# Load-metered pacing of the side generators: counting Vector and Scalar engine work and delaying background steps through the mixer phase

A Trainium2 kernel in Tile, reviewed for correctness before it was run.

## The reference

~~~python
import math
import jax
import jax.numpy as jnp
from jax import lax
import numpy as np
D_MODEL = 2048
BATCH = 1
SEQ = 256
DEPTH = 1
DEC_BATCH = 1
DEC_SEQ = 32
PAST_LEN = 256
CHUNK = 64
MIX_WIDTH = D_MODEL // 2
SB_HEADS = 8
SB_HEAD_DIM = MIX_WIDTH // SB_HEADS
SB_BLOCK = 128
LRU_WIDTH = MIX_WIDTH
LRU_BLOCKS = 8
LRU_BLOCK_DIM = LRU_WIDTH // LRU_BLOCKS
LRU_CONV = 4
LRU_C = 8.0
SSD_INNER = MIX_WIDTH
SSD_HEAD_DIM = 64
SSD_HEADS = SSD_INNER // SSD_HEAD_DIM
SSD_GROUPS = 2
SSD_STATE = 128
SSD_CONV = 4
SSD_CONV_DIM = SSD_INNER + 2 * SSD_GROUPS * SSD_STATE
N_BRANCH = 3
N_MEM = 256
XA_HEADS = 4
XA_HEAD_DIM = D_MODEL // XA_HEADS
D_FF = 5632
FFN_CONV = 3
NORM_EPS = 1e-6
IN_SIZES = (MIX_WIDTH, MIX_WIDTH, MIX_WIDTH, LRU_WIDTH, LRU_WIDTH, SSD_INNER, SSD_CONV_DIM, SSD_HEADS, N_BRANCH * D_MODEL)
IN_COLS = sum(IN_SIZES)
IN_SPLITS = tuple(int(s) for s in np.cumsum(IN_SIZES)[:-1])
kernel_name = 'hybrid_stickbreak_rglru_ssd_streaming_step'
def rmsnorm(x, g):
    xf = x.astype(jnp.float32)
    y = xf * lax.rsqrt(jnp.mean(xf * xf, axis=-1, keepdims=True) + NORM_EPS)
    return (y * g.astype(jnp.float32)).astype(x.dtype)
def causal_dwconv(x, buf, w, b):
    K = w.shape[0]
    L = x.shape[1]
    xp = jnp.concatenate([buf.astype(x.dtype), x], axis=1)
    y = b
    for k in range(K):
        y = y + w[k] * xp[:, k:k + L]
    return y, xp[:, L:]
def sb_attend_block(qb, qpos, k, v, kpos):
    z = jnp.einsum('bqhd,bshd->bhqs', qb, k).astype(jnp.float32) * (SB_HEAD_DIM ** -0.5)
    valid = kpos[None, :] < qpos[:, None]
    lneg = jnp.where(valid, jax.nn.log_sigmoid(-z), 0.0)
    after = lax.cumsum(lneg, axis=3, reverse=True) - lneg
    w = jnp.where(valid, jnp.exp(jax.nn.log_sigmoid(z) + after), 0.0)
    return jnp.einsum('bhqs,bshd->bqhd', w.astype(v.dtype), v)
def stick_breaking(q, k, v, q_offset):
    B, L, H, D = q.shape
    kpos = jnp.arange(k.shape[1])
    qpos = q_offset + jnp.arange(L)
    if L <= SB_BLOCK or L % SB_BLOCK:
        return sb_attend_block(q, qpos, k, v, kpos)
    nb = L // SB_BLOCK
    qb = jnp.moveaxis(q.reshape(B, nb, SB_BLOCK, H, D), 1, 0)
    pb = qpos.reshape(nb, SB_BLOCK)
    out = lax.map(lambda a: sb_attend_block(a[0], a[1], k, v, kpos), (qb, pb))
    return jnp.moveaxis(out, 0, 1).reshape(B, L, H, D)
def rg_lru(xc, h0, wa, ba, wx, bx, lam):
    B, L, W = xc.shape
    f32 = jnp.float32
    xf = xc.astype(f32)
    xblk = xf.reshape(B, L, LRU_BLOCKS, LRU_BLOCK_DIM)
    r = jax.nn.sigmoid(jnp.einsum('blnk,nkj->blnj', xblk, wa.astype(f32)).reshape(B, L, W) + ba.astype(f32))
    i = jax.nn.sigmoid(jnp.einsum('blnk,nkj->blnj', xblk, wx.astype(f32)).reshape(B, L, W) + bx.astype(f32))
    log_a = LRU_C * r * jax.nn.log_sigmoid(lam.astype(f32))
    a = jnp.exp(log_a)
    u = jnp.sqrt(-jnp.expm1(2.0 * log_a)) * (i * xf)
    u = u.at[:, 0].add(a[:, 0] * h0.astype(f32))
    def comb(e1, e2):
        a1, b1 = e1
        a2, b2 = e2
        return a1 * a2, a2 * b1 + b2
    _, h = lax.associative_scan(comb, (a, u), axis=1)
    return h.astype(xc.dtype), h[:, -1]
def ssd_chunked(x, dt, a, bm, cm, h0):
    b, L, H, P = x.shape
    G, N = bm.shape[2], bm.shape[3]
    E = H // G
    Q = math.gcd(L, CHUNK)
    nc = L // Q
    f32 = jnp.float32
    xc = x.astype(f32).reshape(b, nc, Q, G, E, P)
    dtc = dt.astype(f32).reshape(b, nc, Q, G, E)
    bc = bm.astype(f32).reshape(b, nc, Q, G, N)
    cc = cm.astype(f32).reshape(b, nc, Q, G, N)
    cum = jnp.cumsum(dtc * a.reshape(G, E), axis=2)
    seg = cum[:, :, :, None] - cum[:, :, None, :]
    causal = jnp.tril(jnp.ones((Q, Q), dtype=bool))[:, :, None, None]
    decay = jnp.exp(jnp.where(causal, seg, -jnp.inf))
    cb = jnp.einsum('bctgn,bcsgn->bctsg', cc, bc)
    y_intra = jnp.einsum('bctsge,bcsgep->bctgep', cb[..., None] * decay * dtc[:, :, None], xc)
    decay_end = jnp.exp(cum[:, :, -1:] - cum)
    s_chunk = jnp.einsum('bcsgn,bcsgep->bcgepn', bc, (decay_end * dtc)[..., None] * xc)
    chunk_decay = jnp.exp(cum[:, :, -1])
    def step(h, inp):
        s_c, d_c = inp
        return h * d_c[..., None, None] + s_c, h
    h_last, h_in = lax.scan(step, h0.astype(f32).reshape(b, G, E, P, N),
                            (jnp.moveaxis(s_chunk, 1, 0), jnp.moveaxis(chunk_decay, 1, 0)))
    h_in = jnp.moveaxis(h_in, 0, 1)
    y_inter = jnp.einsum('bctgn,bcgepn->bctgep', cc, h_in) * jnp.exp(cum)[..., None]
    y = (y_intra + y_inter).reshape(b, L, H, P)
    return y.astype(x.dtype), h_last.reshape(b, H, P, N)
def hybrid_mixer(xn, past_k, past_v, lru_buf, lru_h0, ssd_buf, ssd_h0, lp):
    B, L, _ = xn.shape
    proj = xn @ lp['w_in']
    q, k, v, lx, lg, z, xbc, dt, gate_logits = jnp.split(proj, IN_SPLITS, axis=-1)
    q = q.reshape(B, L, SB_HEADS, SB_HEAD_DIM)
    k = k.reshape(B, L, SB_HEADS, SB_HEAD_DIM)
    v = v.reshape(B, L, SB_HEADS, SB_HEAD_DIM)
    P = past_k.shape[1]
    k_all = jnp.concatenate([past_k.astype(k.dtype), k], axis=1)
    v_all = jnp.concatenate([past_v.astype(v.dtype), v], axis=1)
    o_a = stick_breaking(q, k_all, v_all, P).reshape(B, L, MIX_WIDTH)
    lx_c, lru_buf_new = causal_dwconv(lx, lru_buf, lp['lru_conv_w'], lp['lru_conv_b'])
    h, lru_h = rg_lru(lx_c, lru_h0, lp['lru_wa'], lp['lru_ba'], lp['lru_wx'], lp['lru_bx'], lp['lru_lam'])
    o_b = h * jax.nn.gelu(lg)
    xbc_c, ssd_buf_new = causal_dwconv(xbc, ssd_buf, lp['ssd_conv_w'], lp['ssd_conv_b'])
    xbc_c = jax.nn.silu(xbc_c)
    xs, bm, cm = jnp.split(xbc_c, (SSD_INNER, SSD_INNER + SSD_GROUPS * SSD_STATE), axis=-1)
    dts = jax.nn.softplus(dt.astype(jnp.float32) + lp['ssd_dt_bias'].astype(jnp.float32))
    a = -jnp.exp(lp['ssd_a_log'].astype(jnp.float32))
    xh = xs.reshape(B, L, SSD_HEADS, SSD_HEAD_DIM)
    y, ssd_h = ssd_chunked(xh, dts, a, bm.reshape(B, L, SSD_GROUPS, SSD_STATE),
                           cm.reshape(B, L, SSD_GROUPS, SSD_STATE), ssd_h0)
    y = y + lp['ssd_d'][:, None] * xh
    yg = (y.reshape(B, L, SSD_INNER) * jax.nn.silu(z)).reshape(B, L, SSD_GROUPS, SSD_INNER // SSD_GROUPS)
    o_c = rmsnorm(yg, lp['ssd_norm'].reshape(SSD_GROUPS, SSD_INNER // SSD_GROUPS)).reshape(B, L, SSD_INNER)
    branches = jnp.stack([o_a, o_b, o_c], axis=2)
    gates = jax.nn.sigmoid(gate_logits.reshape(B, L, N_BRANCH, D_MODEL))
    merged = jnp.sum(jnp.einsum('blnk,nkd->blnd', branches, lp['w_branch']) * gates, axis=2)
    return merged @ lp['w_out'], (k, v, lru_buf_new, lru_h, ssd_buf_new, ssd_h)
def mem_kv(mem, g, wk, wv):
    B, M, _ = mem.shape
    mn = rmsnorm(mem, g)
    return ((mn @ wk).reshape(B, M, XA_HEADS, XA_HEAD_DIM), (mn @ wv).reshape(B, M, XA_HEADS, XA_HEAD_DIM))
def cross_attn(xn, mk, mv, wq, wo):
    B, L, _ = xn.shape
    q = (xn @ wq).reshape(B, L, XA_HEADS, XA_HEAD_DIM)
    s = jnp.einsum('blhd,bmhd->bhlm', q, mk.astype(q.dtype)).astype(jnp.float32) * (XA_HEAD_DIM ** -0.5)
    p = jax.nn.softmax(s, axis=-1).astype(q.dtype)
    o = jnp.einsum('bhlm,bmhd->blhd', p, mv.astype(q.dtype)).reshape(B, L, D_MODEL)
    return o @ wo
def conv_ffn(xn, buf, w_up, cw, cb, w_down):
    u, buf_new = causal_dwconv(xn @ w_up, buf, cw, cb)
    g, v = jnp.split(u, 2, axis=-1)
    return (jax.nn.silu(g) * v) @ w_down, buf_new
def trunk_layer(x, mk, mv, past_k, past_v, lru_buf, lru_h, ssd_buf, ssd_h, ffn_buf, lp):
    m, st = hybrid_mixer(rmsnorm(x, lp['norm_mix']), past_k, past_v, lru_buf, lru_h, ssd_buf, ssd_h, lp)
    h = x + m
    h = h + cross_attn(rmsnorm(h, lp['norm_xattn']), mk, mv, lp['w_xq'], lp['w_xo'])
    f, ffn_new = conv_ffn(rmsnorm(h, lp['norm_ffn']), ffn_buf, lp['w_up'], lp['ffn_conv_w'], lp['ffn_conv_b'], lp['w_down'])
    return h + f, st + (ffn_new,)
def setup_inputs(seed: int = 0) -> dict:
    key = jax.random.key(seed)
    ks = iter(jax.random.split(key, 64))
    def nrm(shape, scale):
        return jax.random.normal(next(ks), shape, jnp.float32) * scale
    def gain(shape):
        return 1.0 + nrm(shape, 0.02)
    def unif(shape, lo, hi):
        return jax.random.uniform(next(ks), shape, jnp.float32, lo, hi)
    dt0 = jnp.exp(unif((DEPTH, SSD_HEADS), math.log(1e-3), math.log(1e-1)))
    a_base = unif((DEPTH, LRU_WIDTH), 0.9, 0.999) ** (1.0 / LRU_C)
    a_log = jnp.log(unif((DEPTH, SSD_HEADS), 1.0, 16.0))
    return {
        'x_prompt': nrm((BATCH, SEQ, D_MODEL), 1.0),
        'x_sample': nrm((DEC_BATCH, DEC_SEQ, D_MODEL), 1.0),
        'mem_prompt': nrm((BATCH, N_MEM, D_MODEL), 1.0),
        'cache_sb_k': nrm((DEPTH, DEC_BATCH, PAST_LEN, SB_HEADS, SB_HEAD_DIM), 1.0),
        'cache_sb_v': nrm((DEPTH, DEC_BATCH, PAST_LEN, SB_HEADS, SB_HEAD_DIM), 1.0),
        'cache_mem_k': nrm((DEPTH, DEC_BATCH, N_MEM, XA_HEADS, XA_HEAD_DIM), 1.0),
        'cache_mem_v': nrm((DEPTH, DEC_BATCH, N_MEM, XA_HEADS, XA_HEAD_DIM), 1.0),
        'state_lru_conv': nrm((DEPTH, DEC_BATCH, LRU_CONV - 1, LRU_WIDTH), 1.0),
        'state_lru_h': nrm((DEPTH, DEC_BATCH, LRU_WIDTH), 0.5),
        'state_ssd_conv': nrm((DEPTH, DEC_BATCH, SSD_CONV - 1, SSD_CONV_DIM), 1.0),
        'state_ssd': nrm((DEPTH, DEC_BATCH, SSD_HEADS, SSD_HEAD_DIM, SSD_STATE), 0.1),
        'state_ffn_conv': nrm((DEPTH, DEC_BATCH, FFN_CONV - 1, 2 * D_FF), 1.0),
        'norm_mix': gain((DEPTH, D_MODEL)),
        'w_in': nrm((DEPTH, D_MODEL, IN_COLS), D_MODEL ** -0.5),
        'lru_conv_w': nrm((DEPTH, LRU_CONV, LRU_WIDTH), LRU_CONV ** -0.5),
        'lru_conv_b': nrm((DEPTH, LRU_WIDTH), 0.01),
        'lru_wa': nrm((DEPTH, LRU_BLOCKS, LRU_BLOCK_DIM, LRU_BLOCK_DIM), LRU_BLOCK_DIM ** -0.5),
        'lru_ba': nrm((DEPTH, LRU_WIDTH), 0.01),
        'lru_wx': nrm((DEPTH, LRU_BLOCKS, LRU_BLOCK_DIM, LRU_BLOCK_DIM), LRU_BLOCK_DIM ** -0.5),
        'lru_bx': nrm((DEPTH, LRU_WIDTH), 0.01),
        'lru_lam': jnp.log(a_base) - jnp.log1p(-a_base),
        'ssd_conv_w': nrm((DEPTH, SSD_CONV, SSD_CONV_DIM), SSD_CONV ** -0.5),
        'ssd_conv_b': nrm((DEPTH, SSD_CONV_DIM), 0.01),
        'ssd_dt_bias': dt0 + jnp.log(-jnp.expm1(-dt0)),
        'ssd_a_log': a_log,
        'ssd_d': gain((DEPTH, SSD_HEADS)),
        'ssd_norm': gain((DEPTH, SSD_INNER)),
        'w_branch': nrm((DEPTH, N_BRANCH, MIX_WIDTH, D_MODEL), MIX_WIDTH ** -0.5),
        'w_out': nrm((DEPTH, D_MODEL, D_MODEL), D_MODEL ** -0.5),
        'norm_xattn': gain((DEPTH, D_MODEL)),
        'norm_mem': gain((DEPTH, D_MODEL)),
        'w_xq': nrm((DEPTH, D_MODEL, D_MODEL), D_MODEL ** -0.5),
        'w_xk': nrm((DEPTH, D_MODEL, D_MODEL), D_MODEL ** -0.5),
        'w_xv': nrm((DEPTH, D_MODEL, D_MODEL), D_MODEL ** -0.5),
        'w_xo': nrm((DEPTH, D_MODEL, D_MODEL), D_MODEL ** -0.5),
        'norm_ffn': gain((DEPTH, D_MODEL)),
        'w_up': nrm((DEPTH, D_MODEL, 2 * D_FF), D_MODEL ** -0.5),
        'ffn_conv_w': nrm((DEPTH, FFN_CONV, 2 * D_FF), FFN_CONV ** -0.5),
        'ffn_conv_b': nrm((DEPTH, 2 * D_FF), 0.01),
        'w_down': nrm((DEPTH, D_FF, D_MODEL), D_FF ** -0.5),
        'norm_final': gain((D_MODEL,)),
    }
def reference(x_prompt, x_sample, mem_prompt, cache_sb_k, cache_sb_v, cache_mem_k, cache_mem_v,
              state_lru_conv, state_lru_h, state_ssd_conv, state_ssd, state_ffn_conv,
              norm_mix, w_in, lru_conv_w, lru_conv_b, lru_wa, lru_ba, lru_wx, lru_bx, lru_lam,
              ssd_conv_w, ssd_conv_b, ssd_dt_bias, ssd_a_log, ssd_d, ssd_norm, w_branch, w_out,
              norm_xattn, norm_mem, w_xq, w_xk, w_xv, w_xo, norm_ffn, w_up, ffn_conv_w, ffn_conv_b,
              w_down, norm_final):
    bp = x_prompt.shape[0]
    dtp = x_prompt.dtype
    empty_kv = jnp.zeros((bp, 0, SB_HEADS, SB_HEAD_DIM), dtp)
    zero_lru_conv = jnp.zeros((bp, LRU_CONV - 1, LRU_WIDTH), dtp)
    zero_lru_h = jnp.zeros((bp, LRU_WIDTH), jnp.float32)
    zero_ssd_conv = jnp.zeros((bp, SSD_CONV - 1, SSD_CONV_DIM), dtp)
    zero_ssd = jnp.zeros((bp, SSD_HEADS, SSD_HEAD_DIM, SSD_STATE), jnp.float32)
    zero_ffn_conv = jnp.zeros((bp, FFN_CONV - 1, 2 * D_FF), dtp)
    yp, ys = x_prompt, x_sample
    st_p, st_s, mk_list, mv_list = [], [], [], []
    for l in range(DEPTH):
        lp = dict(norm_mix=norm_mix[l], w_in=w_in[l], lru_conv_w=lru_conv_w[l], lru_conv_b=lru_conv_b[l],
                  lru_wa=lru_wa[l], lru_ba=lru_ba[l], lru_wx=lru_wx[l], lru_bx=lru_bx[l], lru_lam=lru_lam[l],
                  ssd_conv_w=ssd_conv_w[l], ssd_conv_b=ssd_conv_b[l], ssd_dt_bias=ssd_dt_bias[l],
                  ssd_a_log=ssd_a_log[l], ssd_d=ssd_d[l], ssd_norm=ssd_norm[l], w_branch=w_branch[l],
                  w_out=w_out[l], norm_xattn=norm_xattn[l], w_xq=w_xq[l], w_xo=w_xo[l], norm_ffn=norm_ffn[l],
                  w_up=w_up[l], ffn_conv_w=ffn_conv_w[l], ffn_conv_b=ffn_conv_b[l], w_down=w_down[l])
        mk_p, mv_p = mem_kv(mem_prompt, norm_mem[l], w_xk[l], w_xv[l])
        yp, sp = trunk_layer(yp, mk_p, mv_p, empty_kv, empty_kv, zero_lru_conv, zero_lru_h,
                             zero_ssd_conv, zero_ssd, zero_ffn_conv, lp)
        ys, ss = trunk_layer(ys, cache_mem_k[l], cache_mem_v[l], cache_sb_k[l], cache_sb_v[l],
                             state_lru_conv[l], state_lru_h[l], state_ssd_conv[l], state_ssd[l],
                             state_ffn_conv[l], lp)
        st_p.append(sp)
        st_s.append(ss)
        mk_list.append(mk_p)
        mv_list.append(mv_p)
    y_prompt = rmsnorm(yp, norm_final)
    y_sample = rmsnorm(ys, norm_final)
    def stk(lst, i):
        return jnp.stack([s[i] for s in lst], axis=0)
    return (y_prompt, y_sample,
            stk(st_p, 0), stk(st_p, 1), stk(st_p, 2), stk(st_p, 3), stk(st_p, 4), stk(st_p, 5), stk(st_p, 6),
            jnp.stack(mk_list, axis=0), jnp.stack(mv_list, axis=0),
            stk(st_s, 0), stk(st_s, 1), stk(st_s, 2), stk(st_s, 3), stk(st_s, 4), stk(st_s, 5), stk(st_s, 6))
_drawn_inputs = setup_inputs
def setup_inputs(seed=0):
    import zlib
    import numpy as np
    out = dict(_drawn_inputs(seed))
    spreads = {}
    factors = {'lru_ba': 25.131,
     'lru_bx': 8.0,
     'ssd_conv_b': 3.502,
     'ssd_d': 4.71,
     'ssd_norm': 5.528,
     'norm_xattn': 8.0,
     'norm_mem': 2.78,
     'norm_ffn': 2.838,
     'ffn_conv_b': 8.0,
     'norm_final': 7.329,
     'cache_sb_k': 2.806}
    for name, (base, spread) in spreads.items():
        noise = np.random.default_rng([zlib.crc32(name.encode()), seed]).standard_normal(out[name].shape)
        drawn = base * np.exp(spread * noise) if base else spread * noise
        out[name] = jnp.asarray(drawn.astype(out[name].dtype))
    for name, factor in factors.items():
        out[name] = (out[name] * factor).astype(out[name].dtype)
    return out
~~~

## The kernel before

This version passed the check below.

Parts that the change does not touch are left out, as marked.

~~~python
from contextlib import ExitStack
import concourse.bass as bass
import concourse.tile as tile
from concourse import mybir
from concourse._compat import with_exitstack
F32 = mybir.dt.float32
F32R = mybir.dt.float32r
F16 = mybir.dt.float16
BF16 = mybir.dt.bfloat16
I32 = mybir.dt.int32
AF = mybir.ActivationFunctionType
ALU = mybir.AluOpType
AX = mybir.AxisListType
P = 128
NP_ = 256
NS_ = 32
T = NP_ + NS_
D = 2048
KD = D // P
MIXK = 8
DFF = 5632
NFF = DFF // P
EPS = 1e-6
NEG = -1e30
LNEXP_SET = 6
_COLS = {}
_n = 0
for _name, _w in (
    ("g_mix", 16), ("g_x", 16), ("g_mem", 16), ("g_ffn", 16), ("g_fin", 16),
    ("lcw", 32), ("lcb", 8), ("lba", 8), ("lbx", 8), ("lam", 8), ("lh0", 8), ("lcs", 24),
    ("scw", 48), ("scb", 12), ("scs", 36), ("sd", 8), ("sgn", 8), ("dtb", 1), ("alog", 1),
    ("fcw", 264), ("fcb", 88), ("fcs", 176),
):
    _COLS[_name] = (_n, _w)
    _n += _w
NPAR = _n
_OUTS = (
    ("y", (KD, P, T)), ("kt", (8, P, T)), ("vt", (8, P, T)),
    ("lcv", (P, 8, 2, 3)), ("lh", (P, 8, 2)), ("scv", (P, 12, 2, 3)),
    ("ssp", (8, P, P)), ("sss", (8, P, P)), ("fcv", (P, 2 * NFF, 2, 2)),
    ("mk", (KD, P, NP_)), ("mv", (4, 2, P, 512)),
)
RG_ENDS = (3, 7)
NRAW, NWH, NT, NU, NS, NSD = 5, 6, 55, 66, 13, 3
R_IN, R_UP = 9, 6
SLOT = 12
FED = 5
SCALE_BITS = (77 + 127) << 23
UNSCALE_BITS = (127 - 77) << 23
HALF_EXP = 0x7F800000
class Op:
    def __init__(self, n):
        self.h, self.l, self.inv = [None] * n, [None] * n, None
class Unit:
    def __init__(self, done, banks=1):
        self.done = done
        self.banks = banks
        self.ps = self.inv = self.inv2 = self.both = None
class Item:
    def __init__(self, mode, srcs, segs, op=None, more=0, needs=(), pre=None, group=None, run=None, both=False):
        self.mode, self.srcs, self.segs, self.op, self.more, self.both = mode, srcs, segs, op, more, both
        self.needs, self.pre, self.group, self.run = needs, pre, group, run
        self.n = sum(x.shape[1] for x in srcs)
        self.mms = 24 if mode != "s" and group else 3 * self.n // P
        self.raw = self.h = self.l = self.sq = self.scale = self.inv = None
class Group:
    def __init__(self, n):
        self.n, self.got, self.sq, self.scale, self.inv = n, 0, None, None, None
class Ready:
    def __init__(self, h, l, n):
        self.h, self.l, self.n = h, l, n
    def __call__(self):
        return self
    @property
    def over(self):
        return None not in self.h[:self.n] and None not in self.l[:self.n]
class Step:
    def __init__(self, gen):
        self.gen, self.over, self.wait = gen, False, 0
    def step(self):
        if self.wait:
            self.wait -= 1
        elif not self.over:
            try:
                self.wait = (next(self.gen) or 1) - 1
            except StopIteration:
                self.over = True
@with_exitstack
def encoder_step(ctx: ExitStack, tc: tile.TileContext, A):
    nc = tc.nc
    const = ctx.enter_context(tc.tile_pool(name="const", bufs=1))
    wr_p = ctx.enter_context(tc.tile_pool(name="wr", bufs=NRAW))
    wh_p = ctx.enter_context(tc.tile_pool(name="wh", bufs=NWH))
    t_p = ctx.enter_context(tc.tile_pool(name="t", bufs=NT))
    u_p = ctx.enter_context(tc.tile_pool(name="u", bufs=NU))
    s_p = ctx.enter_context(tc.tile_pool(name="s", bufs=NS))
    q_p = ctx.enter_context(tc.tile_pool(name="q", bufs=48))
    gsq_p = ctx.enter_context(tc.tile_pool(name="gsq", bufs=4))
    mm_p = ctx.enter_context(tc.tile_pool(name="mm", bufs=7 - NSD, space=bass.MemoryType.PSUM))
    z_p = ctx.enter_context(tc.tile_pool(name="z", bufs=1, space=bass.MemoryType.PSUM))
    sd_p = ctx.enter_context(tc.tile_pool(name="sd", bufs=NSD, space=bass.MemoryType.PSUM))
    count = [0]
    def nm(x):
        count[0] += 1
        return f"{x}{count[0]}"
    def tt(dtype=F32, name="t"):
        return t_p.tile([P, T], dtype, tag="t", name=nm(name))
    def ut(name):
        return u_p.tile([P, T], F16, tag="u", name=nm(name))
    def small(name, n=1, dtype=F32):
        return q_p.tile([P, n], dtype, tag="q", name=nm(name))
    def st(name="s", dtype=F32):
        return s_p.tile([P, 512], dtype, tag="s", name=nm(name))
    live = {"sd": 0, "mm": 0}
    def sd():
        live["sd"] += 1
        return sd_p.tile([P, 512], F32, tag="sd", name=nm("sd"))
    def room(n=1):
        while live["sd"] + n > NSD:
            yield
    def free(n=1):
        live["sd"] -= n
    V, G, PE = nc.vector, nc.gpsimd, nc.tensor
    def act(out, in_, f, **kw):
        return nc.scalar.activation(out, in_, f, **kw)
    def load_lnexp():
        return nc.scalar.add_instruction(mybir.InstLoadActFuncSet(
            name=nc.get_next_instruction_name(), act_func_set_id=LNEXP_SET, ins=[], outs=[],
            engine=mybir.EngineType.Activation))
    def mm3(out, a, ca, b, cb, start, stop):
        mm(out, a[0][:, ca], b[0][:, cb], start, False)
        mm(out, a[0][:, ca], b[1][:, cb], False, False)
        mm(out, a[1][:, ca], b[0][:, cb], False, stop)
    def log1p(out, e, u):
        V.tensor_scalar(u, e, 1.0, None, ALU.add)
        act(out, u, AF.Ln)
        stt(u, u, -1.0, e, ALU.add, ALU.subtract)
        V.tensor_tensor(out, out, u, ALU.subtract)
    def mm(out, lhsT, rhs, start, stop):
        PE.matmul(out, lhsT, rhs, start=start, stop=stop, skip_group_check=True)
    def stt(out, a, s, b, op0, op1):
        V.scalar_tensor_tensor(out, a, s, b, op0, op1)
    def load(dst, src):
        nc.sync.dma_start(dst, src)
    def f32(x):
        return x.bitcast(F32)
    gmix = const.tile([P, 16], F32, name="gmix")
    par = const.tile([P, NPAR], F32, name="par")
    def pc(name, i=0, n=1):
        o, _ = _COLS[name]
        return par[:, o + i:o + i + n]
    eps = const.tile([P, 1], F32, name="eps")
    one = const.tile([P, 1], F32, name="one")
    tiny = const.tile([P, 1], F32, name="tiny")
    ones = const.tile([P, P], F32, name="ones")
    nones = const.tile([P, P], F32, name="nones")
    ntri = const.tile([P, P], F32R, name="ntri")
    ident = const.tile([P, P], F32, name="ident")
    bones = const.tile([P, P], BF16, name="bones")
    junk = const.tile([P, 2048], BF16, name="junk")
    V.memset(bones, 1.0)
    V.memset(ones, 1.0)
    V.memset(eps, EPS)
    V.memset(one, 1.0)
    V.memset(tiny, 1e-36)
    V.memset(nones, -1.0)
    G.memset(ident, 0.0)
    G.affine_select(out=ident, in_=ident, pattern=[[-1, P]], compare_op=ALU.not_equal, fill=1.0, base=0,
                    channel_multiplier=1)
    xin = [tt(name="xin") for _ in range(KD)]
    acc = tt(name="acc")
    def sum_squares(src, out, n):
        with nc.allow_low_precision(reason="the exponent of the sum is what counts"):
            act(junk[:, 0:n], src, AF.Square, accum_out=out)
    def total_mm(ps, sq, n):
        if n > 1:
            b = small("sum", 2, BF16)
            with nc.allow_low_precision(reason="the exponent of the sum is what counts"):
                V.tensor_reduce(b[:, 0:1], sq, AX.X, ALU.add)
            sq = b[:, 0:1]
        mm(ps[:, 0:1], bones, sq, True, True)
    def total_e(ps):
        e = small("e", 1, I32)
        V.tensor_scalar(e, ps[:, 0:1].bitcast(I32), 1, HALF_EXP, ALU.logical_shift_right, ALU.bitwise_and)
        return e
    def total(sq, n):
        if n > 1:
            b = small("sum", 2, BF16)
            with nc.allow_low_precision(reason="the exponent of the sum is what counts"):
                V.tensor_reduce(b[:, 0:1], sq, AX.X, ALU.add)
            sq = b[:, 0:1]
        yield FED
        yield from room()
        ps = sd()
        total_mm(ps, sq, 1)
        yield 2
        e = total_e(ps)
        free()
        return e
    def scale_of(e, less=0):
        s = small("scale", 1, I32)
        act(s, e, AF.Copy, scale=-1.0, bias=float(SCALE_BITS - (less << 23)))
        return s.bitcast(F32)
    def unscale_of(e, more=0):
        s = small("inv", 1, I32)
        G.tensor_scalar(s, e, float(UNSCALE_BITS + (more << 23)), None, ALU.add)
        return s.bitcast(F32)
    def split_high16(y, n=T, scale=None):
        h = ut("h")
        if scale is None:
# ... lines 211 to 221 left out
    def split_tiles(op, make, count, pace=1, n=T):
        late = []
        for i in range(0, count, pace):
            now = []
            for k in range(i, min(i + pace, count)):
                y, scale = make(k)
                now.append((k, y, scale, split_high16(y, n, scale)))
            for k, y, scale, h in late:
                op.l[k] = split_low16(h, y, n, scale)
                op.h[k] = h
            late = now
            yield
        for k, y, scale, h in late:
            op.l[k] = split_low16(h, y, n, scale)
            op.h[k] = h
# ... lines 237 to 243 left out
    def fetch_w():
# ... lines 245 to 247 left out
        it.raw = wr_p.tile([P, 2048], F32, tag="wr", name=nm("wr"))
        at = 0
        for x in it.srcs:
            w = x.shape[1]
            load(it.raw[:, at:at + w], x)
            at += w
        raw_at[0] += 1
    def square_w():
        it = items[sq_at[0]]
        sq_at[0] += 1
        if it.mode == "r" or (it.mode == "h" and it.group):
            return
        g = it.group
        if g and g.sq is None:
            g.sq = gsq_p.tile([P, 4], BF16, tag="gsq", name=nm("gsq"))
# ... lines 263 to 266 left out
    def scale_mm(spare):
# ... lines 268 to 271 left out
        if it.mode == "h" and not (g and g.scale is not None):
            it.z = spare if spare is not None else z_p.tile([P, 512], F32, tag="z", name=nm("z"))
            total_mm(it.z, g.sq if g else it.sq, g.n if g else 1)
        return it
    def scale_e(it):
        if it.z is not None:
            it.e = total_e(it.z)
    def scale_w(it):
        g = it.group
        if it.z is not None:
            it.scale, it.inv = scale_of(it.e), unscale_of(it.e, it.more)
            if g:
                g.scale, g.inv = it.scale, it.inv
        elif it.mode == "h":
            it.scale, it.inv = g.scale, g.inv
    def high_on_dve(i):
        if i < i_ssd or i_br[2] < i < i_xk - 10 or i_xq < i < i_ffn:
            return i % 2 == 0
        if i < i_br[2]:
            return i % 3 == 0
        if i < i_xk + 2:
            return False
        return i % 3 == 0
    def split_high():
        it = items[split_at[0]]
        n = it.n
        split_at[0] += 1
        if it.mode == "r":
            it.h = wh_p.tile([P, 1024], F32R, tag="wh", name=nm("wh"))
            act(it.h[:, 0:n], it.raw[:, 0:n], AF.Copy)
        elif it.mode == "h":
            it.h = wh_p.tile([P, 2048], F16, tag="wh", name=nm("wh"))
            if high_on_dve(split_at[0]):
                V.tensor_scalar(it.h[:, 0:n], it.raw[:, 0:n], it.scale, None, ALU.mult)
            else:
                act(it.h[:, 0:n], it.raw[:, 0:n], AF.Copy, scale=it.scale)
        return it
    def split_low(it):
        n = it.n
        if it.mode == "r":
            it.l = wh_p.tile([P, 1024], F32R, tag="wh", name=nm("wl"))
            V.tensor_sub(it.l[:, 0:n], it.raw[:, 0:n], f32(it.h)[:, 0:n])
        elif it.mode == "h":
            it.l = wh_p.tile([P, 2048], F16, tag="wh", name=nm("wl"))
            stt(it.l[:, 0:n], it.raw[:, 0:n], it.scale, it.h[:, 0:n], ALU.mult, ALU.subtract)
        it.raw = None
    def split_w():
        split_low(split_high())
    def ahead(i, n):
        j = i
        while n and j < len(items) - 1:
            j += 1
            n -= items[j].mode != "s"
        return j + 1
    def stream(i):
        high = []
        def p0():
            for it in scales:
                scale_e(it)
            for it in scales:
                scale_w(it)
            scales.clear()
        def p1():
            while split_at[0] < ahead(i, 2):
                high.append(split_high())
        def p2():
            for it in high:
                split_low(it)
            while raw_at[0] < ahead(i, NRAW + 1):
                fetch_w()
            while sq_at[0] < ahead(i, 4):
                square_w()
        def p3():
            u, _, _, last = items[i].segs[-1]
            spare = u.ps[0][:, 400:401] if last and u.banks == 1 else None
            while sc_at[0] < ahead(i, 3):
                scales.append(scale_mm(spare))
        return p0, p1, p2, p3
    scales = []
    side = []
    def spawn(gen, first=False):
        s = Step(gen)
        if first:
            side.insert(0, s)
        else:
            side.append(s)
        return s
    def tick():
        for s in list(side):
            s.step()
            if s.over:
                side.remove(s)
    def finish(get):
        while not (get() and get().over):
            tick()
    def run_now(gen):
        for _ in gen:
            pass
    def products(it, inv):
        for u, go, first, last in it.segs:
            if first:
                while live["mm"] + u.banks > 7 - NSD:
                    tick()
                live["mm"] += u.banks
                u.ps = [mm_p.tile([P, 512], F32, tag="mm", name=nm("mm")) for _ in range(u.banks)]
            yield from go(it)
            if last:
                if it.mode == "h":
                    u.inv, u.inv2, u.both = it.inv, it.op.inv, inv
                g = u.done(u)
                if g is not None:
                    spawn(g, True)
    def free_mm(u):
        live["mm"] -= u.banks
    def run_items(lo, hi):
        for i in range(lo, hi):
            it = items[i]
            if not it.segs:
                continue
            parts = stream(i)
            for n in it.needs:
                finish(n)
            inv = None
            if it.both:
                inv = small("uinv")
                G.tensor_tensor(inv, it.inv, it.op.inv, ALU.mult)
            if it.run:
                it.run(inv)
            calls, at = products(it, inv), 0
            ns = 4 if it.group else max(1, round(it.mms / SLOT))
            for k in range(ns):
                while at < it.mms * (k + 1) // ns:
                    next(calls)
                    at += 1
                for p in parts[4 * k // ns:4 * (k + 1) // ns]:
                    p()
                if k == ns - 1:
                    run_now(calls)
                tick()
    def still(u, xh, xl, n, k0, nk, col, first, last):
        def go(it):
            ps = u.ps[0][:, 0:n]
            for k in range(nk):
                h, l = it.h[:, col + k * P:col + (k + 1) * P], it.l[:, col + k * P:col + (k + 1) * P]
                a, b = xh[k0 + k][:, 0:n], xl[k0 + k][:, 0:n]
                mm(ps, h, a, first and k == 0, False)
                yield
                mm(ps, h, b, False, False)
                yield
                mm(ps, l, a, False, last and k == nk - 1)
                yield
        return u, go, first, last
    def add_r(srcs, xh, xl, done, n=T, needs=(), pre=None):
        u = Unit(done)
        k0 = 0
        for c, x in enumerate(srcs):
            nk = x.shape[1] // P
            items.append(Item("r", [x], [still(u, xh, xl, n, k0, nk, 0, c == 0, c == len(srcs) - 1)],
                              needs=needs[c:c + 1], pre=pre if c == len(srcs) - 1 else None))
            k0 += nk
    def add_unit(srcs, op, done, n=T, needs=(), pre=None, more=0, both=False):
        u = Unit(done)
        nk = sum(x.shape[1] for x in srcs) // P
        items.append(Item("h", srcs, [still(u, op.h, op.l, n, 0, nk, 0, True, True)], op, more, needs, pre, both=both))
    def add_units(srcs, op, dones, n=T, needs=(), pre=None, more=0, run=None, both=True):
        segs, col = [], 0
        for x, done in zip(srcs, dones):
            segs.append(still(Unit(done), op.h, op.l, n, 0, x.shape[1] // P, col, True, True))
            col += x.shape[1]
        items.append(Item("h", srcs, segs, op, more, needs, pre, run=run, both=both))
    def ev(u, out, ts=slice(0, T)):
        ps = u.ps[0][:, ts]
        if u.inv is None:
            V.tensor_tensor(out, ps, S[:, ts], ALU.mult)
        else:
# ... lines 447 to 489 left out
    S = const.tile([P, T], F32, name="S")
# ... lines 491 to 534 left out
    def sb_head(h):
# ... lines 536 to 545 left out
        for i, c in enumerate((0, 128, 160)):
            PE.transpose(vp[:, i * 128:(i + 1) * 128], v[:, c:c + 128], ident)
        yield
        zm, e, vtok = st("zm"), st("e"), st("vtok")
        W = slice(0, 480)
# ... lines 551 to 558 left out
        sp = st("sp")
        stt(sp[:, W], zm[:, W], 0.0, e[:, W], ALU.max, ALU.add)
        yield
        G.tensor_tensor(sp[:, 480:512], sp[:, 256:288], sp[:, 448:480], ALU.add)
# ... lines 563 to 633 left out
    lcv = const.tile([P, 8, 2, 3], F32, name="lcv")
    lh = const.tile([P, 8, 2], F32, name="lh")
    lp_c = const.tile([P, 8], F32, name="lp_c")
    lp_m2c = const.tile([P, 8], F32, name="lp_m2c")
    lp_ba = const.tile([P, 8], F32, name="lp_ba")
    lp_bx = const.tile([P, 8], F32, name="lp_bx")
    rg = {}
    hist_l = const.tile([P, 8, 3], F32, name="hist_l")
    def make_rg_params():
# ... lines 643 to 646 left out
        log1p(lp_c, lp_ba, lp_bx)
        V.tensor_scalar(lp_m2c, lam, -1.0, 0.0, ALU.mult, ALU.max)
        V.tensor_add(lp_c, lp_c, lp_m2c)
        V.tensor_scalar(lp_m2c, lp_c, -4.0, None, ALU.mult)
# ... lines 651 to 677 left out
    def rg_group(last):
        C = slice(0, T)
        live = {}
        js = range(max([e + 1 for e in RG_ENDS if e < last] + [0]), last + 1)
        yield
        for j in js:
# ... lines 684 to 729 left out
    scv = const.tile([P, 12, 2, 3], F32, name="scv")
    hist_s = const.tile([P, 12, 3], F32, name="hist_s")
    row16 = const.tile([P, 16], F32R, name="row16")
    pair8 = const.tile([P, 8], F32, name="pair8")
    par2 = const.tile([P, 2], F32, name="par2")
    side2 = const.tile([P, P], F32, name="side2")
    ss = {}
    def make_ssd_params():
# ... lines 738 to 740 left out
        a = const.tile([P, 1], F32, name="ssa")
# ... lines 742 to 761 left out
    def ssd_dt_gen(x):
        C = slice(0, T)
# ... lines 764 to 771 left out
        yield
        stt(x[:, C], x[:, C], 0.0, l[:, C], ALU.max, ALU.add)
        V.tensor_scalar(e[:, C], x[:, C], ss["a"][:, 0:1], None, ALU.mult)
        f = tt(name="keep")
# ... lines 776 to 833 left out
    def ssd_bc_gen(g, b, c):
# ... lines 835 to 841 left out
        for i, o in enumerate((0, 128, 160)):
            PE.transpose(bp[:, i * 128:(i + 1) * 128], b[:, o:o + 128], ident)
        mm(cp[:, 0:256], b[:, 0:128], c[:, 0:256], True, True)
        mm(cp[:, 256:384], b[:, 128:256], c[:, 128:256], True, True)
# ... lines 846 to 870 left out
    def ssd_pair(j, z, deps):
# ... lines 872 to 874 left out
        C = slice(0, T)
# ... lines 876 to 908 left out
        for i, o in enumerate((0, 128, 160)):
            PE.transpose(xp[:, i * 128:(i + 1) * 128], x[:, o:o + 128], ident)
        yield
        xd, xw = st("xd"), st("xw")
# ... lines 913 to 968 left out
    C = slice(0, T)
# ... lines 970 to 1000 left out
    def x_again(j):
# ... lines 1002 to 1004 left out
        return pre
    def normed_later(j, h, key, name, op, parts=False):
        if parts:
            hi, lo = tt(F32R, "xh"), tt(F32R, "xl")
# ... lines 1009 to 1020 left out
        if last:
            yield
            yield from norm_scale(norm.pop("acc"), S, D, more=[last])
            xa[key] = spawn(split_normed(op, [t[:, C] for t in hres], name, S))
    def out_evac(j):
        def done(u):
# ... lines 1027 to 1045 left out
    def h_split(ps):
        g, ginv = gain["g_x"]
        tot = small("tot")
        V.tensor_reduce(tot, ps[:, C], AX.X, ALU.max)
        e = total_e(tot)
        scale, inv = scale_of(e, 9), unscale_of(e, 9)
# ... lines 1052 to 1061 left out
    def gains(name, src):
        sq, g = small("gsum", 2, BF16), const.tile([P, 16], F32, name="s" + name)
# ... lines 1064 to 1080 left out
    Sm = const.tile([P, NP_], F32, name="Sm")
    def mem_gen():
        a = tt(name="macc")
        M = slice(0, NP_)
# ... lines 1085 to 1101 left out
        for j in range(KD):
# ... lines 1103 to 1105 left out
            raws[j] = None
            while j == KD // 2 and "last gate" not in gate:
                yield
            stt(r[:, M], r[:, M], g[:, j:j + 1], Sm, ALU.mult, ALU.mult)
# ... lines 1110 to 1118 left out
    XS = 512 ** -0.5
# ... lines 1120 to 1136 left out
    def mv_evac(h):
        def done(u):
            while h and not (("av", h - 1) in xa and xa["av", h - 1].over):
                yield
            for i, ps in enumerate(u.ps):
# ... lines 1142 to 1149 left out
    def softmax_rows(ps, e, rows):
        w = tt(name="smx")
        V.tensor_reduce(w[:, 0:rows], ps[:, 0:256 * rows].rearrange("p (a b) -> p a b", b=256), AX.X, ALU.max, negate=True)
        V.tensor_scalar(w[:, 0:rows], w[:, 0:rows], XS, None, ALU.mult)
        yield
# ... lines 1155 to 1162 left out
    def sample_gen():
# ... lines 1164 to 1195 left out
        for mt in range(2):
            PE.transpose(sp[:, mt * 128:(mt + 1) * 128], s1[:, mt * 128:(mt + 1) * 128], ident)
        yield
        yield from softmax_rows(sp, e, 1)
# ... lines 1200 to 1202 left out
        for mt in range(2):
            PE.transpose(pp[:, mt * 128:(mt + 1) * 128], e[:, mt * 128:(mt + 1) * 128], ident)
        yield
        act(s1[:, 0:256], pp[:, 0:256], AF.Copy)
        free()
        xa["ps"] = s1
    def score_gen(h):
        while qx[4 * h + 3] is None or (h and ("av", h - 1) not in xa):
            yield
        qs, ks = [], []
# ... lines 1213 to 1231 left out
        for mt in range(2):
            for lt in range(2):
                PE.transpose(pp[:, mt * 256 + lt * 128:mt * 256 + lt * 128 + 128],
                             e[:, lt * 256 + mt * 128:lt * 256 + mt * 128 + 128], ident)
        yield
# ... lines 1237 to 1275 left out
    fcv = const.tile([P, 2 * NFF, 2, 2], F32, name="fcv")
    hist_f = const.tile([P, 2 * NFF, 2], F32, name="hist_f")
# ... lines 1278 to 1314 left out
    YGROUPS = ((0, 1), (1, 2), (2, 4), (4, 7), (7, 10), (10, 13), (13, 16))
    def ytiles(j):
        return next(g for g in YGROUPS if g[0] <= j < g[1])
    def down_evac(j, last):
        def done(u):
# ... lines 1320 to 1332 left out
            if j == y0:
                norm["y"] = wr_p.tile([P, 1024], F32, tag="wr", name=nm("y")) if y1 - y0 > 1 else tt(name="y")
# ... lines 1335 to 1360 left out
    def split_branch(n, gens):
        def go():
            for g in gens:
                while not (g() and g().over):
                    yield
            yield from split_op(op_o[n], oy[n], osq[n])
        return spawn(go())
    def gates(n, js):
        for i in js:
# ... lines 1370 to 1406 left out
    def mv_mm(u, k0, first, last):
        def go(it):
            for k in range(4):
                for mt, ps in enumerate(u.ps):
                    a, b = [x[k0 + k][:, mt * 128:(mt + 1) * 128] for x in (op_mem.h, op_mem.l)]
                    h, l = it.h[:, k * 512:(k + 1) * 512], it.l[:, k * 512:(k + 1) * 512]
                    mm(ps, a, h, first and k == 0, False)
                    yield
                    mm(ps, a, l, False, False)
                    yield
                    mm(ps, b, h, False, last and k == 3)
                    yield
        return u, go, first, last
    def xv(h):
        u = Unit(mv_evac(h), 2)
# ... lines 1422 to 1450 left out
        xv(h)
    i_xo = len(items)
    def xo(js, half, needs=()):
        add_units([A["w_xo"][j, half] for j in js], op_ox[half], [xo_evac(j, half) for j in js], needs=needs)
    av = lambda h: [lambda: xa.get(("av", h))]
    for half in range(2):
        for j in range(0, KD, 2):
            xo((j, j + 1), half, av(2 * half + 1) if j == 0 else ())
    def up(b):
        j0, n = blocks[b]
        for j in range(j0, j0 + n):
            for i, done in ((j, up_g(j)), (NFF + j, up_v(j))):
                if 2 * j < R_UP:
                    add_r(two("w_up", i), hh_, hl_, done, needs=[Ready(hh_, hl_, 8 * c + 8) for c in range(2)])
                else:
                    add_unit(two("w_up", i), op_f, done, needs=[lambda: xa.get("f")] if 2 * j == R_UP and i == j else ())
    def down(b):
        n = blocks[b][1]
        w = 16 // n
        for j in range(0, KD, w):
            js = range(j, j + w)
            add_units([A["w_dn"][i, b] if n == 8 else A["w_dl"][i] for i in js], op_fa[b],
                      [down_evac(i, b == len(blocks) - 1) for i in js], needs=[lambda: ff["g", b]] if j == 0 else ())
    i_ffn = len(items)
    up(0)
    for b in range(1, len(blocks)):
        up(b)
        down(b - 1)
    i_last = len(items)
    down(len(blocks) - 1)
    def fetch_x(ks):
        for k in ks:
            load(xin[k][:, C], A["xt"][k])
    def split_x(ks):
        for k in ks:
            xh[k], xl[k] = split_scaled(xin[k][:, C], gmix[:, k:k + 1])
    E = mybir.EngineType
    ctx.enter_context(tc.manual_schedule(engines={E.PE, E.Activation, E.DVE, E.Pool}))
    load_lnexp()
    for b in range(len(blocks)):
        ff["g", b] = Step(None)
    fetch_w()
    load(gmix, A["par"][:, 0:16])
    fetch_x(range(0, 4))
    fetch_w()
    fetch_x(range(4, 6))
    fetch_w()
    fetch_x(range(6, 8))
    fetch_w()
    fetch_w()
    fetch_x(range(8, 16))
    load(par, A["par"])
    sq_at[0] = sc_at[0] = 4
    split_w()
    split_x(range(0, 4))
    split_w()
    split_x(range(4, 6))
    split_w()
    split_x(range(6, 8))
    split_w()
    make_sb_masks()
    run_items(0, 2)
    split_x(range(8, 12))
    run_items(2, 4)
    split_x(range(12, 16))
    acc2 = tt(name="acc")
    for k in range(KD):
        if k in (4, 8):
            run_items(k // 4 + 3, k // 4 + 4)
        q = (acc, acc2)[k] if k < 2 else tt()
        act(q[:, C], xin[k][:, C], AF.Square)
        if k > 1:
            a = (acc, acc2)[k % 2]
            (G, V)[k % 2].tensor_tensor(a[:, C], a[:, C], q[:, C], ALU.add)
    spawn(gains("g_mix", gmix))
    def first_norm(a, b):
        yield 2
        yield from norm_scale(a, S, D, more=[b])
        sb["S"] = True
    spawn(first_norm(acc, acc2), True)
    acc2 = None
    run_items(6, 8)
    xs = [t[:, C] for t in xin]
    xa["x"] = spawn(split_normed(op_x, xs, "g_mix", S))
    xin = xs = None
    run_items(8, i_rg - 8)
    make_rg_params()
    xa["o", 0] = split_branch(0, [lambda h=h: sb.get(("g", h)) for h in range(8)])
    run_items(i_rg - 8, i_ssd - 8)
    make_ssd_params()
    for n in ("g_x", "g_mem", "g_ffn"):
        spawn(gains(n, pc(n, 0, 16)))
    run_items(i_ssd - 8, i_br[1] - 20)
    xa["o", 1] = split_branch(1, [lambda j=j: rg.get(("g", j)) for j in RG_ENDS])
    run_items(i_br[1] - 20, i_br[2])
    xa["o", 2] = split_branch(2, [lambda j=j: ss.get(("g", j)) for j in range(8)])
    mem_step["g"] = spawn(mem_gen())
    run_items(i_br[2], i_xk)
    def merged_split():
        while gate.get("merged", 0) < KD:
            yield
        yield from split_op(op_m, merged, msq, 2)
    xa["m"] = spawn(merged_split())
    run_items(i_xk, i_xq)
    xa["smp"] = spawn(sample_gen())
    make_ffn_params()
    run_items(i_xq, i_last)
    while side:
        tick()
    load_lnexp()
    run_items(i_last, len(items))
    while side:
        tick()
    load(A["lcv"], lcv)
    load(A["lh"], lh)
    load(A["scv"], scv)
    load(A["fcv"], fcv)
    run_now(norm_scale(norm.pop("acc"), S, D, more=[norm.pop("last")]))
    for j in range(KD):
        V.tensor_tensor(hres[j][1], hres[j][1], S, ALU.mult)
        j0, j1 = ytiles(j)
        if j + 1 == j1:
            load(A["y"][j0:j + 1].rearrange("j p t -> p j t"),
                 hres[j][0][:, 0:(j + 1 - j0) * T].rearrange("p (j t) -> p j t", t=T))
def kernel(**inputs):
    import numpy as _np
    import concourse.bacc as _bacc
    import concourse.tile as _tile
    from concourse import mybir as _mybir
    from concourse.bass_utils import run_bass_kernel_spmd as _run
    x = {k: _np.asarray(v) for k, v in inputs.items()}
    f = _np.float32
    def tiles(w):
        k, m = w.shape
        return w.reshape(k // 1024, 8, 128, m // 128, 128).transpose(3, 0, 2, 1, 4).reshape(m // 128, k // 1024, 128, 1024)
    def feat(v):
        v = v.reshape(-1, v.shape[-1])
        return v.reshape(v.shape[0], -1, 128).transpose(2, 1, 0)
    def cols(v):
        v = v.reshape(-1, v.shape[-1])
        return v.reshape(v.shape[0], -1, 128).transpose(2, 0, 1).reshape(128, -1)
    def head_pad(v):
        out = _np.zeros((128, 1), f)
        out[0:16, 0] = v.reshape(-1)
        return out
    w_in = x["w_in"][0]
    dt_pad = _np.zeros((D, 128), f)
    dt_pad[:, 0:16] = w_in[:, 7680:7696]
    w_in = _np.concatenate([w_in[:, 0:7680], dt_pad, w_in[:, 7696:]], axis=1)
    packed = {
        "g_mix": cols(x["norm_mix"]), "g_x": cols(x["norm_xattn"]), "g_mem": cols(x["norm_mem"]),
        "g_ffn": cols(x["norm_ffn"]), "g_fin": cols(x["norm_final"]),
        "lcw": cols(x["lru_conv_w"][0]), "lcb": cols(x["lru_conv_b"]), "lba": cols(x["lru_ba"]),
        "lbx": cols(x["lru_bx"]), "lam": cols(x["lru_lam"]), "lh0": cols(x["state_lru_h"][0]),
        "lcs": feat(x["state_lru_conv"][0, 0]).reshape(128, -1),
        "scw": cols(x["ssd_conv_w"][0]), "scb": cols(x["ssd_conv_b"]),
        "scs": feat(x["state_ssd_conv"][0, 0]).reshape(128, -1),
        "sd": cols(_np.repeat(x["ssd_d"][0], 64)[None]), "sgn": cols(x["ssd_norm"]),
        "dtb": head_pad(x["ssd_dt_bias"]), "alog": head_pad(x["ssd_a_log"]),
        "fcw": cols(x["ffn_conv_w"][0]), "fcb": cols(x["ffn_conv_b"]),
        "fcs": feat(x["state_ffn_conv"][0, 0]).reshape(128, -1),
    }
    xall = _np.concatenate([x["x_prompt"][0], x["x_sample"][0]], axis=0)
    cmk = x["cache_mem_k"][0, 0]
    h0 = x["state_ssd"][0, 0]
    arrays = {
        "par": _np.concatenate([packed[n] for n in _COLS], axis=1),
        "xt": xall.T.reshape(KD, 128, T),
        "memt": x["mem_prompt"][0].T.reshape(KD, 128, NP_),
        "ckt": x["cache_sb_k"][0, 0].transpose(1, 2, 0),
        "cv": x["cache_sb_v"][0, 0].reshape(2, 128, 8, 128).transpose(2, 1, 0, 3).reshape(8, 128, 256),
        "lwax": _np.concatenate([x["lru_wa"][0], x["lru_wx"][0]], axis=2),
        "sh0": h0.reshape(8, 128, 128),
        "sh0t": h0.reshape(8, 128, 128).transpose(0, 2, 1),
        "cmkt": cmk.transpose(1, 2, 0).reshape(4, 2, 2, 128, 256).transpose(0, 1, 3, 2, 4).reshape(4, 2, 128, 512),
        "cmv": x["cache_mem_v"][0, 0].reshape(2, 128, 4, 512).transpose(2, 0, 1, 3),
        "w_in": tiles(w_in),
        "w_br": _np.stack([tiles(w) for w in x["w_branch"][0]]),
        "w_out": tiles(x["w_out"][0]), "w_xq": tiles(x["w_xq"][0]), "w_xk": tiles(x["w_xk"][0]),
        "w_xo": tiles(x["w_xo"][0]), "w_up": tiles(x["w_up"][0]),
        "w_xv": x["w_xv"][0].reshape(8, 2, 128, 4, 512).transpose(3, 0, 2, 1, 4).reshape(4, 8, 128, 1024),
        "w_dn": tiles(x["w_down"][0][0:5120]),
        "w_dl": x["w_down"][0][5120:].reshape(4, 128, 16, 128).transpose(2, 1, 0, 3).reshape(16, 128, 512),
    }
    arrays = {k: _np.ascontiguousarray(v) for k, v in arrays.items()}
    nc = _bacc.Bacc("TRN2", target_bir_lowering=False, num_devices=1)
    A = {}
    for name, a in arrays.items():
        A[name] = nc.dram_tensor(f"in_{name}", a.shape, _mybir.dt.from_np(a.dtype), kind="ExternalInput").ap()
    for name, shape in _OUTS:
        A[name] = nc.dram_tensor(f"out_{name}", shape, F32, kind="ExternalOutput").ap()
# ... lines 1642 to 1648 left out
    def conv(v):
        n = v.shape[1]
        return [v[:, :, g].transpose(2, 1, 0).reshape(-1, n * 128) for g in range(2)]
    lcv, scv, fcv = conv(o["lcv"]), conv(o["scv"]), conv(o["fcv"])
# ... lines 1653 to 1669 left out
~~~

## The change

The weight stream runs at a fixed rhythm of PE slots, while evacuations, attention heads, LRU groups and SSD pairs run as side generators stepped once per `tick()`. This version estimates the DVE and ACT cycles put into each slot by wrapping `nc.vector` and `act`, and lets the estimate drain by `SLOT_WORK` per tick. When the estimated backlog of either engine passes `MOST_WORK`, a side step is postponed, at most `MOST_LATE` ticks in a row. Weight splits should then not queue behind bursts of background work. Pacing is on only from item 8 to `i_xk`.

~~~diff
--- before.py
+++ after.py
@@ -73,9 +73,11 @@
         return self
     @property
     def over(self):
         return None not in self.h[:self.n] and None not in self.l[:self.n]
+SLOT_WORK, MOST_WORK, MOST_LATE = 1500, 2400, 4
 class Step:
+    late = 0
     def __init__(self, gen):
         self.gen, self.over, self.wait = gen, False, 0
     def step(self):
         if self.wait:
@@ -119,10 +121,28 @@
         while live["sd"] + n > NSD:
             yield
     def free(n=1):
         live["sd"] -= n
-    V, G, PE = nc.vector, nc.gpsimd, nc.tensor
+    class Metered:
+        def __init__(self, engine, key, start):
+            self.engine, self.key, self.start = engine, key, start
+        def __getattr__(self, name):
+            f = getattr(self.engine, name)
+            def go(out, *a, **kw):
+                n = 1
+                for x in out.shape[1:]:
+                    n *= x
+                work[self.key] += n + self.start
+                return f(out, *a, **kw)
+            return go
+    work, paced = {"dve": 0, "act": 0}, [False]
+    G, PE = nc.gpsimd, nc.tensor
+    V = Metered(nc.vector, "dve", 120)
     def act(out, in_, f, **kw):
+        n = 1
+        for x in out.shape[1:]:
+            n *= x
+        work["act"] += n + 200
         return nc.scalar.activation(out, in_, f, **kw)
     def load_lnexp():
         return nc.scalar.add_instruction(mybir.InstLoadActFuncSet(
             name=nc.get_next_instruction_name(), act_func_set_id=LNEXP_SET, ins=[], outs=[],
@@ -356,9 +376,15 @@
         else:
             side.append(s)
         return s
     def tick():
+        for key in work:
+            work[key] = max(0, work[key] - SLOT_WORK)
         for s in list(side):
+            if paced[0] and max(work.values()) > MOST_WORK and s.late < MOST_LATE:
+                s.late += 1
+                continue
+            s.late = 0
             s.step()
             if s.over:
                 side.remove(s)
     def finish(get):
@@ -1532,8 +1558,9 @@
     run_items(6, 8)
     xs = [t[:, C] for t in xin]
     xa["x"] = spawn(split_normed(op_x, xs, "g_mix", S))
     xin = xs = None
+    paced[0] = True
     run_items(8, i_rg - 8)
     make_rg_params()
     xa["o", 0] = split_branch(0, [lambda h=h: sb.get(("g", h)) for h in range(8)])
     run_items(i_rg - 8, i_ssd - 8)
@@ -1550,8 +1577,9 @@
         while gate.get("merged", 0) < KD:
             yield
         yield from split_op(op_m, merged, msq, 2)
     xa["m"] = spawn(merged_split())
+    paced[0] = False
     run_items(i_xk, i_xq)
     xa["smp"] = spawn(sample_gen())
     make_ffn_params()
     run_items(i_xq, i_last)
~~~

## The check

The check is the build for the chip, then a run in the instruction-level simulator with its race detector on. The run must end, and the outputs must be finite and agree with the reference within bounds. The ways it can end:

A. it passes
B. a data race: two accesses to the same memory (SBUF, PSUM or DRAM) that nothing orders, a PSUM bank conflict among them
C. a semaphore race: a wait that different increments can meet, or an increment or clear that is not ordered with a wait and can change what the wait sees
D. deadlock or hang: instructions wait on each other for ever, whether the build finds the cycle, the simulator stops, or the run times out
E. NaN or inf turns up in an output or on the way
F. wrong values: finite, but they differ from the reference by more than the check allows
G. a read of memory that was never written or still holds another tile's data, or an access out of bounds
H. the build refuses the kernel: no space, an operand or instruction that the hardware rules do not allow, or a check of the builder such as low-precision accumulation
I. the chip stops the program with an error

## The review, before the run

No arithmetic, address or dtype changes. What changes is the order in which instructions are issued to the manually scheduled engines. The risks are therefore Python-level breakage, loops that no longer end, generator order that was only implicit, and slot counts.

**Wrapper.** `go(out, *a, **kw)` forwards every argument. `out` also binds if it is passed by keyword.
- All visible `V` calls put the output first: `memset`, `tensor_scalar`, `tensor_tensor`, `tensor_reduce`, `scalar_tensor_tensor`, `tensor_sub`, `tensor_add`.
- Whole tiles such as `bones` need `.shape`, which tiles have.
- `work` is bound before the first call. The wrapper keeps no tile reference after returning, so `it.raw = None` and `xin = xs = None` keep their effect.

**Termination.** `tick()` subtracts 1500 on every call, and a step is skipped at most 4 times before `s.late < MOST_LATE` fails. Every generator therefore advances at least once in 5 ticks. `finish`, the `live["mm"]` loop and `while side: tick()` still make progress. `yield 2` and `yield FED` only stretch.

**PSUM.**
- `mm` banks are counted by `live["mm"]` against 7-3=4. A late evacuation makes `products` tick until a bank is free.
- `sd` banks are counted against 3, and in the visible `total` the claim follows `room()` with no yield between.
- A generator that holds one `sd` bank while waiting for another could stall. The bodies of `sb_head` and `ssd_pair` that would show this are not visible.
- The spare column 400 belongs to `stream`, which is not paced. Its read in `p0` keeps its place, and a later evacuation only extends the bank's life.

**Weight pools.** `wr`, `wh` and `gsq` in the paced window are driven by `stream`, so their order is unchanged.

**u pool (66).** In the `i_br[2]` block there are `op_x` 32, `op_o[2]` 16 and half of `op_mem` 16, which is 64 plus 2 in transit. The half-way stop `"last gate" not in gate` is a flag, not a count of ticks. Delay does not raise this peak.

**t pool (55).** When pacing starts, 16 `xin` and 32 split tiles are live, 48 in all.
- Nine early q/k/v units can add 9 tiles while `split_normed` frees `xin`.
- Items 8–17 give about 20 ticks. At the worst rate that is 4 splits, so about 48-4+9=53, plus a head output. This fits if `xin` tiles are freed one by one.
- Later, a slow second LRU group overlaps the SSD intake (8 z, 12 conv tiles) and `oy` tiles. No counter guards this.

**s pool (13).** This deserves the least trust. A head takes `zm`, `e`, `vtok`, `sp` and more, and new heads arrive about every 12 ticks.
- A DVE split adds 2168 in one part, so bursts cross 2400 regularly and heads stretch.
- A third head in flight at about 6 tiles each would exceed 13 and deadlock the slots.
- Two things restrain it. Plain `spawn` appends, so older generators see the budget first. New work must also pass `room()`.

**Implicit order.** Evacuations enter at the front, so a newer one may already run before an older one that waits, for example on `S`. Visible consumers wait on named state: `split_branch` on `.over`, `merged_split` on `gate.get("merged", 0) < KD`. Whether the hidden gate and LRU bodies do the same is not visible.

**Races and numerics.** Tile still derives the waits from the traced accesses. Reordering independent steps does not change any sum's operands. Items 0 to 7, the cross attention and the FFN are outside the window.

The remaining doubt is a slot deadlock found at build. The late cap, older-first priority and the flags make a pass more likely.

A 0.58, B 0.02, C 0.01, D 0.28, E 0.01, F 0.03, G 0.02, H 0.04, I 0.01

Forecast: A.

## The result

The version deadlocked.

~~~text
DeadlockException: Deadlock detected!
Tile wr157_757 (needed by I-758, InstDMACopy from kernel.py::164) is waiting for a slot of tag 'wr' of pool 'wr' (bufs=5); all of that tag's slots are held by wr124_569, wr129_604, wr134_638, wr137_668, wr144_706.
Tile k138_670 (needed by I-671, InstTensorTensor from kernel.py::135) is waiting for a slot of tag 't' of pool 't' (bufs=55); all of that tag's slots are held by k126_585, kc118_534, kc70_310, q127_588, v130_606, vc119_535, vc71_311, xh32_185, xh34_189, xh36_193, xh38_197, xh42_205, xh44_209, xh48_217, xh50_221, xh60_278, xh62_282, xh64_286, xh66_290, xh76_334, xh78_338, xh80_342, xh82_346, xin10_118, xin11_119, xin12_120, xin13_121, xin14_122, xin15_123, xin16_124, xin1_109, xin2_110, xin3_111, xin4_112, xin5_113, xin6_114, xin7_115, xin8_116, xin9_117, xl33_186, xl35_190, xl37_194, xl39_198, [cut]
If the tiles on a line above must be live at the same time, raise bufs= for their tag or give some of them another tag.
  line 1670, in kernel: with _tile.TileContext(nc, schedule_with_timeline_sim=True) as tc:
~~~

## The repair

A later version passed the same check. Against the failing version:

~~~diff
--- before.py
+++ after.py
@@ -68,19 +68,19 @@
         self.n, self.got, self.sq, self.scale, self.inv = n, 0, None, None, None
 class Ready:
     def __init__(self, h, l, n):
         self.h, self.l, self.n = h, l, n
     def __call__(self):
         return self
     @property
     def over(self):
         return None not in self.h[:self.n] and None not in self.l[:self.n]
-SLOT_WORK, MOST_WORK, MOST_LATE = 1500, 2400, 4
+SLOT_WORK, MOST_WORK, MOST_LATE = 1500, 2400, 1
 class Step:
     late = 0
     def __init__(self, gen):
         self.gen, self.over, self.wait = gen, False, 0
     def step(self):
         if self.wait:
             self.wait -= 1
         elif not self.over:
             try:
@@ -1553,23 +1553,24 @@
         yield 2
         yield from norm_scale(a, S, D, more=[b])
         sb["S"] = True
     spawn(first_norm(acc, acc2), True)
     acc2 = None
     run_items(6, 8)
     xs = [t[:, C] for t in xin]
     xa["x"] = spawn(split_normed(op_x, xs, "g_mix", S))
     xin = xs = None
-    paced[0] = True
     run_items(8, i_rg - 8)
     make_rg_params()
     xa["o", 0] = split_branch(0, [lambda h=h: sb.get(("g", h)) for h in range(8)])
-    run_items(i_rg - 8, i_ssd - 8)
+    run_items(i_rg - 8, i_rg - 2)
+    paced[0] = True
+    run_items(i_rg - 2, i_ssd - 8)
     make_ssd_params()
     for n in ("g_x", "g_mem", "g_ffn"):
         spawn(gains(n, pc(n, 0, 16)))
     run_items(i_ssd - 8, i_br[1] - 20)
     xa["o", 1] = split_branch(1, [lambda j=j: rg.get(("g", j)) for j in RG_ENDS])
     run_items(i_br[1] - 20, i_br[2])
     xa["o", 2] = split_branch(2, [lambda j=j: ss.get(("g", j)) for j in range(8)])
     mem_step["g"] = spawn(mem_gen())
     run_items(i_br[2], i_xk)
~~~

## Which parts matter

Each of these was run through the same check:

- only the part of the repair at lines 77 to 77 (from `SLOT_WORK, MOST_WORK, MOST_LATE = 1500, 2400, 4`) of the failing version: deadlocked, as before
- only the part of the repair at lines 1562 to 1562 (from `paced[0] = True`) of the failing version: passed the check
- only the part of the repair at lines 1566 to 1566 (from `run_items(i_rg - 8, i_ssd - 8)`) of the failing version: deadlocked, as before

## Why

**What the message counts.** The `t` pool has 55 slots.
- The printed holders include all 16 `xin` tiles and all 16 `xh` tiles.
- Seven more are named `k126`, `q127`, `v130`, `kc70`, `vc71`, `kc118` and `vc119`.
- The list is cut after four `xl` tiles. Twelve slots remain, as many as the other `xl` of the 16 pairs that `split_x` makes.

So 16 + 32 + 7 = 55, and `k138` is the 56th. Not one `xin` tile has been given back.

**Order of events.** I-671 is an `InstTensorTensor` issued at line 135, which is `return f(out, *a, **kw)` in `Metered`. By name and operation it fits the evacuation of a product by `V.tensor_tensor(out, ps, S[:, ts], ALU.mult)`.

DVE is under `tc.manual_schedule`, so it runs in code order. I-671 is the earlier of the two waiters, so nothing traced before it is waiting for a slot. The holders must therefore still have accesses or releases traced after I-671, or behind work that is.

After `xin = xs = None`, the `xin` tiles live on only in the generator `split_normed(op_x, xs, "g_mix", S)`. I-671 thus waits for a slot that the `xin` tiles have not given up, and the reads that free them come later in code and stand, directly or through other work, behind I-671.

The `wr` line follows from the `t` line. `wr157` is fetched in `p2` after `split_low`, whose DVE instruction ends a raw tile's use. The fetch (I-758) waits for raw tiles whose low splits are queued on DVE behind I-671.

**Why the change produces this order.** The version before had the same tiles and bufs and passed. The wrapper issues the same instructions, so only the skip in `tick()` alters the order. A product's evacuation, which claims a `t` tile, is inserted at the front by `spawn(g, True)`. The `split_normed` step, which frees `xin` tiles, was appended. When the meter is past 2400, the freeing step is postponed. `paced[0] = True` stands directly after that spawn, while the `xin`, `xh` and `xl` tiles occupy 48 of the 55 slots. The seven other tiles use up the margin; by their name numbers, `kc70` and `vc71` were made even before `xh76`, so before pacing began.

**Which repair lines matter.**
- Removing `paced[0] = True` at line 1562 passed alone. In that form nothing sets the flag, so pacing never runs. It proves that the deadlock needs pacing, and says nothing of where. That the early stretch is to blame is shown by the full repair, which passed where `MOST_LATE` at 1 with the early start did not.
- `MOST_LATE` 4 → 1 alone still deadlocked, so even one skip at a time is too much in that window.
- Turning the flag on at `i_rg - 2` as well, with the early line kept, still deadlocked.

The full repair passed: the old code order is kept exactly until `i_rg - 2`, and pacing runs from there. This removes the bad order in the crowded stretch and does not just silence the check. Nothing guards the `t` count, however; the safety is one of placement.

**Not settled.** Removing line 1562 and pacing from `i_rg - 2` with `MOST_LATE` still at 4 was not run, so whether the value 1 is needed is open. The part runs print no message of their own. The body of `split_normed` is left out, so the exact ticks skipped are not shown. The meter counts from the first instruction, paced or not; whether a backlog from the start helped is also open.

## On a chip

No program reaches a chip, because the exception is raised during the build (`with _tile.TileContext(...)`). The order itself would be harmful: the Trainium skill's TensorE page says the Vector engine's queue is strict FIFO, so an instruction waiting for memory that only later Vector instructions free would hang.

## The review in hindsight

The review listed the right pool and the right moment, then closed the doubt: "At the worst rate that is 4 splits, so about 48-4+9=53, plus a head output. This fits if `xin` tiles are freed one by one."

That compares totals at the end of 20 ticks. It assumes four releases come before the claims that need them, although a slot count on an in-order engine must hold at every claim. With no release yet, its own figures give 48+9=57, over 55.

Two visible lines argued against counting on early releases. `spawn(g, True)` puts the claiming evacuations ahead of the appended split. `split_tiles` keeps each `y` in `late` for one more step, and if the hidden `split_normed` works this way, the first release comes a step later still.

The review saw the first of these ("Evacuations enter at the front") and used it only for data order. For the `s` pool it called appending a restraint, "older generators see the budget first", which holds among appended generators but not against front-inserted work. A margin of two tiles, less a head output, deserved more suspicion than the `s` pool, which it trusted least.

The `kc` and `vc` tiles come from lines left out and are no fault of the count. It did give D its second-highest chance and named a slot deadlock found at build.

## What to carry to other kernels

When a change delays background steps, sort them into those that claim slots of a tag and those that free them, and see which kind the delay hits. Under a fixed engine order, count the slots at each claim with no release yet made that the code order does not guarantee. A bound on lateness is no proof of safety: here even one skip at a time deadlocked where at least 48 of 55 slots were already taken, and pacing passed once it began later with that bound.
